# A change to a kernel

A Trainium2 kernel in Tile. Each change is traced through the code before it is run; then its result is given, and at the end why.

## The reference

~~~python
import jax
import jax.numpy as jnp
from jax import lax
import numpy as np
D_MODEL = 1024
BATCH = 1
SEQ = 2048
DEPTH = 1
N_MIXERS = 2
N_HEADS = 16
HEAD_DIM = D_MODEL // N_HEADS
KV_LATENT = D_MODEL // 4
IDX_HEADS = 8
IDX_DIM = 64
TOPK_MAX = 256
Q_BLOCK = 128
POOL_WINDOWS = (2, 4, 8, 16)
POOL_GROUPS = len(POOL_WINDOWS)
POOL_GROUP_DIM = D_MODEL // POOL_GROUPS
D_FF = -(-(8 * D_MODEL) // (3 * 256)) * 256
Q_COLS = N_HEADS * HEAD_DIM
QIDX_COLS = IDX_HEADS * IDX_DIM
A_IN_DIM = Q_COLS + KV_LATENT + QIDX_COLS + IDX_DIM + IDX_HEADS
N_A_LAYERS = (DEPTH + N_MIXERS - 1) // N_MIXERS
N_B_LAYERS = DEPTH // N_MIXERS
DEEPNORM_ALPHA = (2 * DEPTH) ** 0.25
DEEPNORM_BETA = (8 * DEPTH) ** -0.25
LN_EPS = 1e-5
RMS_EPS = 1e-6
kernel_name = 'hybrid_dsa_pool_deepnorm'
def alibi_slopes(n_heads):
    return jnp.exp2(-8.0 * jnp.arange(1, n_heads + 1, dtype=jnp.float32) / n_heads)
def layer_norm(x, g, b):
    xf = x.astype(jnp.float32)
    mu = jnp.mean(xf, axis=-1, keepdims=True)
    var = jnp.mean(jnp.square(xf - mu), axis=-1, keepdims=True)
    y = (xf - mu) * lax.rsqrt(var + LN_EPS)
    return (y * g.astype(jnp.float32) + b.astype(jnp.float32)).astype(x.dtype)
def rms_norm(x, g):
    xf = x.astype(jnp.float32)
    y = xf * lax.rsqrt(jnp.mean(jnp.square(xf), axis=-1, keepdims=True) + RMS_EPS)
    return (y * g.astype(jnp.float32)).astype(x.dtype)
def to_blocks(t, n_blocks):
    t = t.reshape((t.shape[0], n_blocks, Q_BLOCK) + t.shape[2:])
    return jnp.swapaxes(t, 0, 1)
def sparse_indexer_attention(h, w_in, w_uk, w_uv, kv_norm_g, w_o):
    bsz, seq, _ = h.shape
    topk = min(TOPK_MAX, seq // 4)
    n_blocks = seq // Q_BLOCK
    proj = h @ w_in
    offs = [Q_COLS, Q_COLS + KV_LATENT, Q_COLS + KV_LATENT + QIDX_COLS,
            Q_COLS + KV_LATENT + QIDX_COLS + IDX_DIM]
    q, c_kv, q_idx, k_idx, w_idx = jnp.split(proj, offs, axis=-1)
    q = q.reshape(bsz, seq, N_HEADS, HEAD_DIM)
    c_kv = rms_norm(c_kv, kv_norm_g)
    q_lat = jnp.einsum('blhd,hcd->blhc', q, w_uk) * (HEAD_DIM ** -0.5)
    q_idx = q_idx.reshape(bsz, seq, IDX_HEADS, IDX_DIM) * (IDX_DIM ** -0.5)
    w_idx = w_idx * (IDX_HEADS ** -0.5)
    slopes = alibi_slopes(N_HEADS)
    key_pos = jnp.arange(seq, dtype=jnp.int32)
    q_pos = key_pos.reshape(n_blocks, Q_BLOCK)
    def block(args):
        ql, qi, wi, qp = args
        rel = jax.nn.relu(jnp.einsum('bqhd,bsd->bqhs', qi, k_idx))
        score = jnp.einsum('bqh,bqhs->bqs', wi, rel).astype(jnp.float32)
        causal = key_pos[None, :] <= qp[:, None]
        score = jnp.where(causal[None], score, -jnp.inf)
        _, sel = lax.top_k(score, topk)
        valid = sel <= qp[None, :, None]
        c_sel = jax.vmap(lambda cb, ib: cb[ib])(c_kv, sel)
        logits = jnp.einsum('bqhc,bqkc->bhqk', ql, c_sel).astype(jnp.float32)
        dist = (qp[None, :, None] - sel).astype(jnp.float32)
        logits = logits - slopes[None, :, None, None] * dist[:, None]
        logits = jnp.where(valid[:, None], logits, -jnp.inf)
        p = jax.nn.softmax(logits, axis=-1).astype(c_sel.dtype)
        return jnp.einsum('bhqk,bqkc->bqhc', p, c_sel)
    o_lat = lax.map(block, (to_blocks(q_lat, n_blocks), to_blocks(q_idx, n_blocks),
                            to_blocks(w_idx, n_blocks), q_pos))
    o_lat = jnp.swapaxes(o_lat, 0, 1).reshape(bsz, seq, N_HEADS, KV_LATENT)
    o = jnp.einsum('blhc,hcd->blhd', o_lat, w_uv).reshape(bsz, seq, Q_COLS)
    return o @ w_o
def multiscale_pool_mixer(h, w_in, w_grp, scale, w_o):
    bsz, seq, _ = h.shape
    u = (h @ w_in).reshape(bsz, seq, POOL_GROUPS, POOL_GROUP_DIM)
    uf = u.astype(jnp.float32)
    cs = jnp.concatenate([jnp.zeros_like(uf[:, :1]), jnp.cumsum(uf, axis=1)], axis=1)
    end = jnp.arange(1, seq + 1, dtype=jnp.int32)[:, None]
    win = jnp.array(POOL_WINDOWS, dtype=jnp.int32)[None, :]
    start = jnp.maximum(end - win, 0)
    count = (end - start).astype(jnp.float32)
    g_idx = jnp.arange(POOL_GROUPS, dtype=jnp.int32)[None, :]
    mean = (cs[:, 1:] - cs[:, start, g_idx]) / count[None, :, :, None]
    pooled = (mean - uf).astype(h.dtype)
    y = jnp.einsum('blgc,gcd->blgd', pooled, w_grp).reshape(bsz, seq, D_MODEL) * scale
    return y @ w_o
def swiglu_ffn(h, w_gu, w_down):
    gate, up = jnp.split(h @ w_gu, 2, axis=-1)
    return (jax.nn.silu(gate) * up) @ w_down
def setup_inputs(seed: int = 0) -> dict:
    key = jax.random.key(seed)
    ks = jax.random.split(key, 17)
    nrm = jax.random.normal
    f32 = jnp.float32
    d = D_MODEL
    return {
        'x': nrm(ks[0], (BATCH, SEQ, d), f32),
        'a_w_in': nrm(ks[1], (N_A_LAYERS, d, A_IN_DIM), f32) * d ** -0.5,
        'a_w_uk': nrm(ks[2], (N_A_LAYERS, N_HEADS, KV_LATENT, HEAD_DIM), f32) * KV_LATENT ** -0.5,
        'a_w_uv': nrm(ks[3], (N_A_LAYERS, N_HEADS, KV_LATENT, HEAD_DIM), f32) * KV_LATENT ** -0.5,
        'a_kv_norm_g': 1.0 + 0.02 * nrm(ks[4], (N_A_LAYERS, KV_LATENT), f32),
        'a_w_o': nrm(ks[5], (N_A_LAYERS, Q_COLS, d), f32) * (Q_COLS ** -0.5) * DEEPNORM_BETA,
        'b_w_in': nrm(ks[6], (N_B_LAYERS, d, d), f32) * d ** -0.5,
        'b_w_grp': nrm(ks[7], (N_B_LAYERS, POOL_GROUPS, POOL_GROUP_DIM, POOL_GROUP_DIM), f32) * POOL_GROUP_DIM ** -0.5,
        'b_scale': 1.0 + 0.1 * nrm(ks[8], (N_B_LAYERS, d), f32),
        'b_w_o': nrm(ks[9], (N_B_LAYERS, d, d), f32) * (d ** -0.5) * DEEPNORM_BETA,
        'f_w_gu': nrm(ks[10], (DEPTH, d, 2 * D_FF), f32) * d ** -0.5,
        'f_w_down': nrm(ks[11], (DEPTH, D_FF, d), f32) * (D_FF ** -0.5) * DEEPNORM_BETA,
        'ln_mix_g': 1.0 + 0.02 * nrm(ks[12], (DEPTH, d), f32),
        'ln_mix_b': 0.02 * nrm(ks[13], (DEPTH, d), f32),
        'ln_ffn_g': 1.0 + 0.02 * nrm(ks[14], (DEPTH, d), f32),
        'ln_ffn_b': 0.02 * nrm(ks[15], (DEPTH, d), f32),
    }
def reference(x, a_w_in, a_w_uk, a_w_uv, a_kv_norm_g, a_w_o, b_w_in, b_w_grp, b_scale, b_w_o,
              f_w_gu, f_w_down, ln_mix_g, ln_mix_b, ln_ffn_g, ln_ffn_b):
    h = x
    for i in range(DEPTH):
        j = i // N_MIXERS
        if i % N_MIXERS == 0:
            mix = sparse_indexer_attention(h, a_w_in[j], a_w_uk[j], a_w_uv[j], a_kv_norm_g[j], a_w_o[j])
        else:
            mix = multiscale_pool_mixer(h, b_w_in[j], b_w_grp[j], b_scale[j], b_w_o[j])
        h = layer_norm(DEEPNORM_ALPHA * h + mix, ln_mix_g[i], ln_mix_b[i])
        h = layer_norm(DEEPNORM_ALPHA * h + swiglu_ffn(h, f_w_gu[i], f_w_down[i]), ln_ffn_g[i], ln_ffn_b[i])
    return h
_drawn_inputs = setup_inputs
def setup_inputs(seed=0):
    import zlib
    import numpy as np
    out = dict(_drawn_inputs(seed))
    spreads = {}
    factors = {'a_kv_norm_g': 8.0,
     'ln_mix_g': 2.771,
     'ln_ffn_g': 8.252,
     'ln_ffn_b': 8.229,
     'ln_mix_b': 6.164}
    for name, (base, spread) in spreads.items():
        noise = np.random.default_rng([zlib.crc32(name.encode()), seed]).standard_normal(out[name].shape)
        drawn = base * np.exp(spread * noise) if base else spread * noise
        out[name] = jnp.asarray(drawn.astype(out[name].dtype))
    for name, factor in factors.items():
        out[name] = (out[name] * factor).astype(out[name].dtype)
    return out
~~~

## The kernel

This version passes the check below. Parts that the changes do not touch are left out, as marked.

~~~python
# ... lines 1 to 6 stand in the diff
from concourse import mybir
from concourse.masks import make_identity
F32 = mybir.dt.float32
F32R = mybir.dt.float32r
F16 = mybir.dt.float16
BF16 = mybir.dt.bfloat16
I32 = mybir.dt.int32
U16 = mybir.dt.uint16
I16 = mybir.dt.int16
I8 = mybir.dt.int8
AF = mybir.ActivationFunctionType
ALU = mybir.AluOpType
AX = mybir.AxisListType
PSUM = bass.MemoryType.PSUM
DRAM = bass.MemoryType.DRAM
P = 128
D = 1024
T = 2048
KT = D // P
H = 16
HD = 64
NPAIR = H // 2
C = 256
IH = 8
TOPK = 256
DFF = 2816
NFF = DFF // P
NB = T // P
QUART = 512
NQUART = T // QUART
BPQ = QUART // P
ALPHA = 2.0 ** 0.25
NEG = -1.0e30
OFF_Q, OFF_C, OFF_QI, OFF_KI, OFF_WI = 0, 1024, 1280, 1792, 1856
WCOLS = 1056
XB = 8
NSM, NAQ, NPT = 14, 2, 4
PIECES, AHEAD = {1: 2, 2: 2}, {1: 2, 2: 1}
EARLY = 0, 5, 8
NEV, NRL, NRAW = 3, 2, 2
# ... lines 47 to 52 stand in the diff
    return [(0, n)] if n <= 512 else [(0, 512), (512, n - 512)]
def wide(n):
    if n == 640:
        c = 384
    elif n <= 1024:
        return [(0, n)]
    else:
        c = {1152: 768, 1280: 768, 1408: 896, 1536: 768, 1664: 768, 1792: 896}.get(n, 1024)
    return [(0, c), (c, n - c)]
def trunk(tc, x, w_in, w_uk, w_uv, kv_g, w_o, w_gu, w_down, lm_g, lm_b, lf_g, lf_b, out, stop=99):
    nc = tc.nc
    store = nc.scalar
    es = ExitStack()
    cst = es.enter_context(tc.tile_pool(name="cst", bufs=1))
    dram = es.enter_context(tc.tile_pool(name="dram", bufs=1, space=DRAM))
    class Banks:
        def __init__(self, name, **tags):
            self.tags = tags
            self.name = name
        def __enter__(self):
            self.cm = tc.tile_pool(name=self.name, bufs=1, space=PSUM, reuse_waits="tile")
            self.pool = self.cm.__enter__()
            return self
        def __exit__(self, *a):
            return self.cm.__exit__(*a)
        def __call__(self, tag):
            n, w = self.tags[tag]
            return self.pool.tile([P, 512 * w], F32, name=tag, tag=tag, bufs=n)
    ident = cst.tile([P, P], F32, name="ident")
    make_identity(nc, ident)
    phalf = cst.tile([P, BPQ], F32, name="phalf")
# ... lines 84 to 98 stand in the diff
    ks = dram.tile([NPAIR, 2, P, T], F32, name="ks")
    vs = dram.tile([T, D], F32, name="vs")
    os_ = dram.tile([NPAIR, P, T], F32, name="os_")
    rsd = dram.tile([NB, H, P], F32, name="rsd")
    hs = dram.tile([T, D], F32, name="hs")
    ht = [dram.tile([KT, P, QUART], F32, name=f"ht{q}") for q in range(NQUART)]
    gs = [dram.tile([NFF // 2, P, T // 2], F32, name=f"gs{i}") for i in range(7)]
    wkv = dram.tile([4, 2, P, D], F32, name="wkv")
    xs = dram.tile([NQUART, KT, 2, P, QUART], F32, name="xs")
    class Two:
        def __init__(self, first, second):
            self.first, self.second = first, second
        def tile(self, shape, dt, **k):
            return (self.first if k.get("tag") in ("wh", "wl", "wr", "hx01", "hx11", "s2", "s3") else self.second).tile(shape, dt, **k)
    def f(ap):
        return ap.bitcast(F32)
    def col(t, i):
        return t[:, i:i + 1]
    def split_lo(lo, src, hi, eng=None):
        (eng or nc.vector).tensor_tensor(out=lo, in0=src, in1=f(hi), op=ALU.subtract)
    def rsqrt_small(pool, var, eps, scale, tag, w=1, eng=nc.vector):
        v, y, t, z = (pool.tile([P, w], F32, name=tag + c, tag=tag + c, bufs=3) for c in "vytz")
        eng.tensor_scalar(out=v, in0=var, scalar1=scale, scalar2=eps, op0=ALU.mult, op1=ALU.add)
        nc.gpsimd.tensor_tensor(out=y, in0=v, in1=phalf[:, :w], op=ALU.pow)
        if w == 1:
            nc.vector.scalar_tensor_tensor(t, y, v, y, op0=ALU.mult, op1=ALU.mult)
        else:
            eng.tensor_tensor(out=t, in0=y, in1=y, op=ALU.mult)
            eng.tensor_tensor(out=t, in0=t, in1=v, op=ALU.mult)
        eng.tensor_scalar(out=t, in0=t, scalar1=-0.5, scalar2=1.5, op0=ALU.mult, op1=ALU.add)
        eng.tensor_tensor(out=z, in0=t, in1=y, op=ALU.mult)
        return z
    def wview(t, dims):
        n = int(np.prod(dims))
        pat = {2: "p (a b) -> p a b", 3: "p (a b c) -> p a b c"}[len(dims)]
        return t[:, :n].rearrange(pat, **dict(zip("abc", dims)))
    def load_split(pool, tag, dims, loads, nraw=NRAW, nhi=NHI, nlo=NLO, cols=WCOLS):
        raw = pool.tile([P, cols], F32, name=tag + "raw", tag=tag + "raw", bufs=nraw)
        hi = pool.tile([P, cols], F32R, name=tag + "hi", tag=tag + "hi", bufs=nhi)
        lo = pool.tile([P, cols], F32R, name=tag + "lo", tag=tag + "lo", bufs=nlo)
# ... lines 139 to 141 left out
        nc.gpsimd.tensor_scalar(out=hi[:, :n], in0=raw[:, :n], scalar1=1.0, scalar2=1.0, op0=ALU.mult, op1=ALU.mult)
        split_lo(lo[:, :n], raw[:, :n], hi[:, :n], nc.gpsimd)
        return wview(hi, dims), wview(lo, dims)
    def transposed(pool, bk, tag, src, t0, bufs, natbufs=2, nat=None, spill=None):
        his, los = [], []
        for kt in range(KT):
            if nat is not None:
                if kt % 4 == 0:
                    for a in range(BPQ):
                        nc.sync.dma_start(out=nat[a][:, kt * P:(kt + 4) * P], in_=src[t0 + a * P:t0 + (a + 1) * P, kt * P:(kt + 4) * P])
                xn = [nat[a][:, kt * P:(kt + 1) * P] for a in range(BPQ)]
            else:
                xt = pool.tile([P, BPQ, P], F32, name=tag + "n", tag=tag + "n", bufs=natbufs)
                nc.sync.dma_start(out=xt, in_=src[t0:t0 + QUART, kt * P:(kt + 1) * P].rearrange("(a p) c -> p a c", p=P))
                xn = [xt[:, a, :] for a in range(BPQ)]
            tp = bk("tp")
            for a in range(BPQ):
# ... lines 159 to 179 left out
    def mm3(o, terms):
        n = len(terms)
        for i, (lh, ll, rh, rl) in enumerate(terms):
# ... lines 183 to 197 left out
    def kv_weights():
        for i, w in enumerate((w_uk, w_uv)):
            u3 = w.rearrange("h (kt p) d -> p kt h d", p=P)
            for g in range(2):
                raw, hi, lo = S[7 + g][:, :D], S[9][:, :D].bitcast(F32R), S[10][:, :D].bitcast(F32R)
# ... lines 203 to 210 left out
        lo = pp.tile([P, WCOLS], F32R, name="wlo", tag="wlo", bufs=NLO)
# ... lines 212 to 214 left out
    def evac(pe, o, scale, dst, tok):
        hi, lo = (pe.tile([P, QUART], F32R, name=t, tag=t, bufs=NEV) for t in ("evh", "evl"))
        nc.scalar.activation(hi, o, AF.Copy, scale=scale)
        nc.vector.scalar_tensor_tensor(lo, o, scale, f(hi), op0=ALU.mult, op1=ALU.subtract)
# ... lines 219 to 226 left out
    def index_part(pp, pq, pe, bk, st, t):
        t0 = t * QUART
        tok = slice(t0, t0 + QUART)
        n0 = 8 if t == 1 else 12
        xx = transposed(pp, bk, "x", x, t0, XB, nat=[S[b] for b in range(n0, n0 + 4)], spill=xs[t] if t in (1, 2) else None)
        xh, xl = xx
        kst = st["kst"]
# ... lines 234 to 243 left out
        halves = [load_split(pp, "w", (4, C + IH), [
# ... lines 245 to 248 left out
        st["ct"] = cth, ctl
        cs = []
        ss = pq.tile([P, BPQ], F32, name="ss", tag="ss", bufs=2)
        for a in range(BPQ):
            sl = slice(a * P, (a + 1) * P)
            cb = bk("mm")
            mm3(cb[:, :C + IH], [(xh[k][:, sl], xl[k][:, sl], halves[k // 4][0][:, k % 4, :], halves[k // 4][1][:, k % 4, :]) for k in range(KT)])
# ... lines 256 to 258 left out
            nc.gpsimd.tensor_scalar(out=st["wi"][t * BPQ + a], in0=c[:, C:C + IH], scalar1=float(np.float32(IH ** -0.5)), scalar2=1.0, op0=ALU.mult, op1=ALU.mult)
            sq = pq.tile([P, C], F32, name="sq", tag="cn", bufs=2)
            nc.scalar.activation(sq, c[:, :C], AF.Square, accum_out=col(ss, a))
        rs = rsqrt_small(pq, ss, 1e-6, 1.0 / C, "rms", BPQ, nc.gpsimd)
        for a in range(BPQ):
            sl = slice(a * P, (a + 1) * P)
            cn = pq.tile([P, C], F32, name="cn", tag="cn", bufs=2)
            nc.vector.scalar_tensor_tensor(cn, cs[a][:, :C], col(rs, a), st["gb"], op0=ALU.mult, op1=ALU.mult)
# ... lines 267 to 269 left out
            tv = tp[:, :2 * P].rearrange("p (k q) -> p k q", k=2)
            nc.scalar.copy(cth[:, :, sl], tv)
            split_lo(ctl[:, :, sl], tv, cth[:, :, sl])
        return xx
    def scores(pq, bk, st, b):
        q0 = b * P
        wi = st["wi"][b]
        for h in range(IH):
# ... lines 278 to 283 left out
            for (w0, wn) in wide((b + 1) * P):
                o = bk("sc")
                for (s0, n) in chunks(wn):
                    for c in range(2):
                        nc.tensor.matmul(o[:, s0:s0 + n], lhsT=qd[:, c, h % 4, :], rhs=st["kst"][:, w0 + s0:w0 + s0 + n], start=(c == 0), stop=(c == 1))
                rl = pq.tile([P, 1024], F32, name="rl", tag="rl", bufs=NRL)
                nc.scalar.activation(rl[:, :wn], o[:, :wn], AF.Relu)
                sv = S[b][:, w0:w0 + wn]
                if h == 0:
                    nc.vector.tensor_scalar(out=sv, in0=rl[:, :wn], scalar1=wi[:, 0:1], scalar2=0.0, op0=ALU.mult, op1=ALU.add)
                else:
                    nc.vector.scalar_tensor_tensor(sv, rl[:, :wn], wi[:, h:h + 1], sv, op0=ALU.mult, op1=ALU.add)
        dg = S[b][:, q0:q0 + P]
        nc.gpsimd.affine_select(out=dg, in_=dg, pattern=[[-1, P]], compare_op=ALU.is_ge, fill=NEG, base=0, channel_multiplier=1)
    def heads_part(pp, pe, bk, t, xx):
        t0 = t * QUART
        tok = slice(t0, t0 + QUART)
        if xx is None:
            xx = reloaded(pp, "x", xs[t], XB)
        for j in range(NPAIR):
            o = proj_tile(pp, bk, xx, [(lambda v: v, w3[:, :, j * P:(j + 1) * P])])
            evac(pe, o, 0.125, qs[j], tok)
    def kv_part(pp, pe, bk, st, t):
        t0 = t * QUART
        tok = slice(t0, t0 + QUART)
        cth, ctl = st["ct"]
        for g in range(2):
            wh, wl = kv_load(pp, g)
            for jj in range(4):
                o = bk("mm")
                w2 = slice(2 * jj, 2 * jj + 2)
                mm3(o, [(wh[:, k, w2, :], wl[:, k, w2, :], cth[:, k, :], ctl[:, k, :]) for k in range(2)])
                evac(pe, o, 1.0, ks[4 * g + jj], tok)
        for g in range(2):
            wh, wl = kv_load(pp, 2 + g)
            for a in range(BPQ):
                sl = slice(a * P, (a + 1) * P)
                o = bk("mm")
                mm3(o, [(cth[:, k, sl], ctl[:, k, sl], wh[:, k, :, :], wl[:, k, :, :]) for k in range(2)])
                ve = pe.tile([P, 512], F32, name="ve", tag="evl", bufs=NEV)
                nc.scalar.copy(ve, o)
# ... lines 325 to 382 stand in the diff
            for i, b in enumerate(blocks):
                L = (b + 1) * P
                junk = tk.tile([P, T], I8, name="jv", tag="jv", bufs=1)
                nc.vector.tensor_scalar(out=junk[:, :L], in0=data(b), scalar1=col(tv, i), scalar2=lim - (L - TOPK),
                                        op0=ALU.is_lt, op1=ALU.add, accum_out=col(cnt, i))
# ... lines 388 to 407 stand in the diff
        sgn, neq, r = (small(tk, "s" + k) for k in ("sgn", "neq", "r"))
        s = tk.tile([P, T], I8, name="s", tag="v16", bufs=2)
        u = tk.tile([P, T], I8, name="u", tag="v16", bufs=2)
        nc.scalar.activation(s[:, :L], S[b], AF.Sign, bias=thr, scale=-1.0, accum_out=sgn)
        nc.scalar.activation(u[:, :L], s[:, :L], AF.Square, accum_out=neq)
        nc.vector.tensor_tensor(out=r, in0=neq, in1=sgn, op=ALU.subtract)
        nc.vector.tensor_scalar(out=r, in0=r, scalar1=0.5, scalar2=-float(TOPK), op0=ALU.mult, op1=ALU.add)
        ft = tk.tile([P, T], F32, name="ft", tag="big", bufs=2)
        nc.vector.tensor_tensor_scan(ft[:, :L], one.broadcast_to([P, L]), u[:, :L], r, op0=ALU.add, op1=ALU.subtract)
        nc.vector.scalar_tensor_tensor(ft[:, :L], s[:, :L], -4096.0, ft[:, :L], op0=ALU.mult, op1=ALU.subtract)
        o0 = T - P - b * P
        nc.vector.scalar_tensor_tensor(S[b], ft[:, :L], 1.0e30, kd[:, o0:o0 + L], op0=ALU.mult, op1=ALU.min)
    def attention(ak, ap, apb, bk, qlo, nk, bnd, early, between={}):
        nw = 2 if nk > bnd else 1
        sums_ = sums[b_ // BPQ] if (b_ := qlo // P) == 12 else ak.tile([P, (nk - qlo) // P, H], F32, name=f"sums{b_}")
        sums[b_ // BPQ] = sums_
        ng = (nk - qlo) // 256
        first, second = range(ng // 2), range(ng // 2, ng)
        tasks = [(j, first) for j in range(early)] + [(j, second) for j in range(early)] + [(j, range(ng)) for j in range(early, NPAIR)]
        work = [(i, j, g, g == groups[0], qlo + 256 * (groups[-1] + 1)) for i, (j, groups) in enumerate(tasks) for g in groups]
        keys, live, chained = {}, [0], []
        pcopy = nc.scalar.copy if nk < T else nc.any.tensor_copy
        def pe(ins):
            if chained:
                tc.keep_in_program_order(ins)
        def task(i, j, nkt):
            if i in between:
                between[i]()
            mark["pair"] = tc.cur_priority
            kk, vv = [], []
            for i, (k0, k1) in enumerate([(0, min(bnd, nkt)), (bnd, nkt)][:nw]):
                pool, n = (apb, "b") if i else (ak, "a")
                kk.append([])
                for e in range(2):
                    kt_ = pool.tile([P, 1024], F32R, name="kk" + n, tag="kk" + n, bufs=4)
# ... lines 443 to 445 left out
            for i, (k0, k1) in enumerate([(0, min(bnd, nkt)), (bnd, nkt)][:nw]):
# ... lines 447 to 451 left out
        class Group:
            def __init__(self, i, j, g, new, nkt):
                self.i, self.j, self.g, self.new, self.nkt = i, j, g, new, nkt
                self.q0 = qlo + g * 256
                self.b0 = self.q0 // P
                self.steps = (self.b0 + 2) // 2
# ... lines 458 to 460 left out
            def logits(self):
                j, g, b0, pr = self.j, self.g, self.b0, self.pr
# ... lines 463 to 467 left out
                for e in range(2):
                    slope = float(np.float32(2.0 ** (-8.0 * (2 * j + e + 1) / H)))
# ... lines 470 to 473 left out
                    for i in range(2):
                        L = (b0 + i + 1) * P
                        pr[e, i] = []
                        for wi_, (w0, wn) in enumerate([(0, min(L, bnd)), (bnd, L - bnd)][:nw]):
                            sm = ap.tile([P, 1024], F32, name="sm", tag="sm", bufs=NSM)
                            nc.gpsimd.tensor_scalar(out=sm[:, :wn], in0=S[b0 + i][:, w0:w0 + wn], scalar1=slope, scalar2=1.0, op0=ALU.mult, op1=ALU.mult)
# ... lines 480 to 486 left out
                            for (s0, n) in [(0, first), (first, wn - first)][:1 + (wn > first)]:
                                for c in range(2):
                                    pe(nc.tensor.matmul(o[:, s0:s0 + n], lhsT=qd[:, c, i * P:(i + 1) * P], rhs=kk[wi_][e][:, s0:s0 + n], start=(c == 0), stop=(c == 1)))
                            nc.vector.tensor_tensor_reduce(out=sm[:, :wn], in0=o, in1=sm[:, :wn], scale=-1.0, scalar=mx[:, i, 0:1] if wi_ else 3.0e38,
                                                           op0=ALU.add, op1=ALU.min, accum_out=mx[:, i, wi_:wi_ + 1])
                            if (i, wi_) == (1, nw - 1):
                                for i_ in range(2):
                                    for w_, (_, n, sm) in enumerate(pr[e, i_]):
                                        nc.scalar.activation(sm[:, :n], sm[:, :n], AF.Exp, bias=mx[:, i_, nw - 1:nw], scale=-1.0, accum_out=su[:, i_, e, w_:w_ + 1])
                                if nw == 2 and e == 1:
                                    nc.vector.tensor_reduce(out=total, in_=su, axis=AX.X, op=ALU.add)
                            self.ready = (e, i, wi_) == (1, 1, nw - 1)
# ... lines 499 to 504 left out
            def turned(self, s):
                out = []
                for kb in (2 * s, 2 * s + 1):
                    i0 = 1 if kb == self.b0 + 1 else 0
# ... lines 509 to 518 left out
            def values(self, turned):
                for kb, i0, n, pt in turned:
                    if kb == 0:
                        self.ob = bk("oc")
                    for e in range(2):
                        pe(nc.tensor.matmul(self.ob[e * HD:(e + 1) * HD, i0 * P:256], lhsT=self.vv[kb][:, e * HD:(e + 1) * HD],
                                            rhs=pt[:, e * n:(e + 1) * n], start=(kb == 0), stop=(kb == self.b0 + 1)))
                if kb == self.b0 + 1:
# ... lines 527 to 536 left out
        for n, grp in enumerate(todo):
            while not grp.ready:
                piece()
            for s in range(grp.steps):
                now = grp.turned(s)
                chained.append(1)
                for _ in range(PIECES[nw]):
# ... lines 544 to 546 left out
                behind = lambda grp=grp, now=now: grp.values(now)
        behind()
    def inverse_sums(pool, bk, b0, b1):
        n = (b1 - b0) * H
        rs = pool.tile([P, P], F32, name="u1", tag="u1", bufs=1)
        nc.vector.reciprocal(rs[:, :n], sums[b0 // BPQ].rearrange("p b h -> p (b h)"))
# ... lines 553 to 555 left out
        store.dma_start(out=rsd[b0:b1].rearrange("b h t -> (b h) t"), in_=rs[:n])
# ... lines 557 to 561 left out
    def layer_norm(pool, parts, gt, bt, tag, st=None, left=1, fast=False):
        w = D // 2
        if st is None:
            st = pool.tile([P, 2, 6], F32, name=tag + "st", tag=tag + "st", bufs=2)
            nc.vector.bn_stats(st[:, 0, :], parts[0])
        nc.vector.bn_stats(st[:, left, :], parts[left])
        mv = pool.tile([P, 2], F32, name=tag + "mv", tag=tag + "mv", bufs=2)
        nc.vector.bn_aggr(mv, st.rearrange("p a b -> p (a b)"))
        rs = rsqrt_small(pool, mv[:, 1:2], 1e-5, 1.0, tag)
        if fast:
            for i, r in enumerate(parts):
                nc.vector.scalar_tensor_tensor(r, r, mv[:, 0:1], gt[:, i * w:(i + 1) * w], op0=ALU.subtract, op1=ALU.mult)
            for i, r in enumerate(parts):
                nc.vector.scalar_tensor_tensor(r, r, rs, bt[:, i * w:(i + 1) * w], op0=ALU.mult, op1=ALU.add)
            return
        nmr = pool.tile([P, 1], F32, name=tag + "nm", tag=tag + "nm", bufs=2)
        nc.vector.scalar_tensor_tensor(nmr, mv[:, 0:1], -1.0, rs, op0=ALU.mult, op1=ALU.mult)
        for i, r in enumerate(parts):
            cs = slice(i * w, (i + 1) * w)
            nc.scalar.activation(r, r, AF.Identity, bias=nmr, scale=rs)
            nc.vector.tensor_tensor(out=r, in0=r, in1=gt[:, cs], op=ALU.mult)
            (nc.vector if i else nc.gpsimd).tensor_tensor(out=r, in0=r, in1=bt[:, cs], op=ALU.add)
# ... lines 584 to 589 left out
    def out_proj(fw, pools, bk):
# ... lines 591 to 611 left out
        def load(b):
            rows = slice(b * P, (b + 1) * P)
            parts = []
            for k in range(2):
# ... lines 616 to 625 left out
                nc.gpsimd.tensor_tensor(out=raw, in0=raw, in1=inv, op=ALU.mult)
# ... lines 627 to 630 left out
        def norm(b, os2):
            rows = slice(b * P, (b + 1) * P)
            r = [fe.tile([P, 512], F32, name="r", tag="cc", bufs=NCC) for n in range(2)]
            for n in range(2):
                cs = slice(n * 512, (n + 1) * 512)
                nc.sync.dma_start(out=r[n], in_=x[rows, cs])
                nc.vector.scalar_tensor_tensor(r[n], r[n], ALPHA, os2[n], op0=ALU.mult, op1=ALU.add)
# ... lines 638 to 641 left out
        def turn(b, r):
            for n in range(2):
# ... lines 644 to 648 left out
                store.dma_start(out=ht[b // BPQ][4 * n:4 * n + 4, :, b % BPQ * P:(b % BPQ + 1) * P].rearrange("k p t -> p k t"), in_=rt)
        gt = None
        for grp in [range(FIRST)] + [[b] for b in range(FIRST, NB)]:
# ... lines 652 to 663 left out
            else:
                in_ = [load(b) for b in grp]
            os2 = [[bk("mm") for n in range(2)] for b in grp]
            if len(grp) > 1:
                order = [(k, i, n) for k in range(KT) for i in range(FIRST) for n in range(2)]
            elif grp[0] == NB - 1:
# ... lines 670 to 679 left out
            if len(grp) > 1:
# ... lines 681 to 683 left out
            pending = [(b, norm(b, os2[i])) for i, b in enumerate(grp)]
# ... lines 685 to 687 left out
    def token_parts(fe, fp, half):
        parts = [[None] * 4 for _ in range(7)]
# ... lines 690 to 696 left out
        def sub(o, a, b):
            nc.vector.tensor_tensor(out=o, in0=a, in1=b, op=ALU.subtract)
        xs_ = {}
        def load(k, n, kt):
            v = fe.tile([P, QUART], F32, name="hx", tag=f"hx{k}{n}", bufs=2 if n else 4)
            nc.sync.dma_start(out=v, in_=ht[2 * half + n][4 * k + kt])
# ... lines 703 to 723 left out
    def weight_parts(fe, tag, src):
# ... lines 725 to 732 left out
        for i, v in enumerate((a11, a12, s2, s3, a22, s1, s4)):
            if i == 2:
                tt(s1, a21, a22, ALU.add)
                tt(s2, s1, a11, ALU.subtract)
            elif i == 3:
                tt(s3, a11, a21, ALU.subtract)
            elif i == 6:
                tt(s4, a12, s2, ALU.subtract)
# ... lines 741 to 745 left out
    def products(fe, fp, bk, wp_, hp, done, between):
# ... lines 747 to 752 left out
        def tt(o, a, b, op=ALU.add):
# ... lines 754 to 758 left out
        for _ in between:
# ... lines 760 to 762 left out
        done(1, 0, tt(tmp("cc", NCC), u3, prod(4), ALU.subtract))
# ... lines 764 to 769 left out
    def gate_up(fe, fp, bk, before):
        g3 = w_gu.rearrange("(kt p) c -> p kt c", p=P)
        for half in range(2):
            more = token_parts(fe, fp, half)
            hp = next(more)
            if half == 0:
                more = itertools.chain(more, before)
            for q in range(NFF // 2):
# ... lines 778 to 782 left out
                def up(m, n, c):
                    nc.vector.tensor_tensor(out=c, in0=c, in1=sil[m, n], op=ALU.mult)
                    g[m, n] = c
                def keep(i, c):
                    store.dma_start(out=gs[i][q, :, half * QUART:(half + 1) * QUART], in_=c)
                n = half * NFF + 2 * q
                products(fe, fp, bk, weight_parts(fe, "wr2" if n else "wr", g3[:, :, c0:c0 + 2 * P]), hp, gate, more)
                products(fe, fp, bk, weight_parts(fe, "wr", g3[:, :, DFF + c0:DFF + c0 + 2 * P]), hp, up, more)
                s1, s2, s4 = (fe.tile([P, QUART], F32, name="cc", tag="cc", bufs=NCC) for _ in range(3))
                for i, c in ((0, g[0, 0]), (1, g[1, 0]), (3, g[1, 1])):
                    keep(i, c)
                for i, o, a, b, op in ((4, s1, g[0, 1], g[1, 1], ALU.add), (6, g[0, 1], g[0, 0], g[0, 1], ALU.subtract),
                                       (5, s2, s1, g[0, 0], ALU.subtract), (2, s4, g[1, 0], s2, ALU.subtract)):
# ... lines 796 to 798 left out
    def down(fe, dp, bk):
        NK = NFF // 2
        NT = NB // 2
        gt, bt = ln_consts(dp, lf_g, lf_b, "lf")
        tag_u3 = ["s1", "s2", "s3", "u1", "u2", "u3"]
        t1, b22, st = {}, {}, {}
        def tile_(tag, bufs, dt=F32):
# ... lines 806 to 812 left out
        def weights(i, k):
# ... lines 814 to 817 left out
            if i == 5:
                b11, b12 = quadrant(tile_("hx01", 2), k, 0, 0), quadrant(tile_("hx11", 2), k, 0, 1)
                b22[k] = quadrant(dp.tile([P, 512], F32, name=f"b22{k}"), k, 1, 1)
                t1[k] = tt(dp.tile([P, 512], F32, name=f"t1{k}", tag=f"t1{k}"), b12, b11, ALU.subtract)
                return tt(b12, b22[k], t1[k], ALU.subtract)
            if i == 6:
                b12 = quadrant(tile_("hx01", 2), k, 0, 1)
                return tt(b12, b22[k], b12, ALU.subtract)
            if i == 4:
                return t1[k]
            if i == 3:
                b21, t2 = quadrant(tile_("hx01", 2), k, 1, 0), tt(tile_("hx11", 2), b22[k], t1[k], ALU.subtract)
                return tt(t2, t2, b21, ALU.subtract)
# ... lines 831 to 864 left out
        def rows(half, i):
            b = i + (i // BPQ + half) * BPQ
            return slice(b * P, (b + 1) * P)
        def residual(o, half, i, n):
            r = dp.tile([P, 512], F32, name="hr", tag="hr", bufs=2)
            nc.sync.dma_start(out=r, in_=hs[rows(half, i), n * 512:(n + 1) * 512])
            nc.vector.scalar_tensor_tensor(o, r, ALPHA, o, op0=ALU.mult, op1=ALU.add)
        def stats(half, i, y):
            st[half, i] = dp.tile([P, 2, 6], F32, name=f"st{half}{i}")
            nc.vector.bn_stats(st[half, i][:, half, :], y)
        def finish(half, i, y0, y1):
            layer_norm(dp, [y0, y1], gt, bt, "l2", st[half, i], 1 - half, half == 0 and i in FASTD)
            for n, y in enumerate((y0, y1)):
                store.dma_start(out=out[rows(half, i), n * 512:(n + 1) * 512], in_=y)
# ... lines 879 to 883 left out
        c11 = [tt(tile_("cc", NCC) if i < NCC else dp.tile([P, 512], F32, name=f"dc{i}"), p[i], u[i], ALU.add) for i in range(NT)]
# ... lines 885 to 888 left out
        for i in range(NT):
            tt(u[i], p[i], u[i], ALU.add)
        p = product(6)
        c21 = [tt(tile_(tag_u3[i], 1) if i < 6 else dp.tile([P, 512], F32, name=f"dv{i}"), p[i], u[i], ALU.add) for i in range(NT)]
# ... lines 893 to 896 left out
        for i in range(NT):
            nc.scalar.copy(c22[i], p[i])
            tt(u[i], p[i], u[i], ALU.add)
        for i in range(NT):
            tt(c22[i], c22[i], c21[i], ALU.add, nc.gpsimd)
# ... lines 902 to 906 left out
        for i in range(NT):
            tt(c21[i], c21[i], p[i], ALU.subtract)
# ... lines 909 to 912 left out
        for nb in LAST:
# ... lines 914 to 927 left out
            for c in range(nb):
                i = i0 + c
                tt(u[i], p[c], u[i], ALU.add)
# ... lines 931 to 937 left out
        for n in names:
            opened.pop(n).__exit__(None, None, None)
    opened = {}
    sbp = pool("sbp", "right")
    s1p = pool("s1p")
    tk = pool("tk")
    s0p = pool("s0p")
    S = {}
    for b in range(NB):
        S[b] = (s0p if b < 8 else s1p if b < 12 else sbp).tile([P, (b + 1) * P], F32, name=f"S{b}")
    kd = tk.tile([P, T], F16, name="kd")
    with later():
        kdi = S[NB - 5].bitcast(I32)
        for k in range(2):
            nc.gpsimd.iota(kdi[:, :T // 2], pattern=[[1, T // 2]], base=k * T // 2 - (T - P), channel_multiplier=-1)
            nc.vector.tensor_copy(kd[:, k * T // 2:(k + 1) * T // 2], kdi[:, :T // 2])
        for b in range(2):
            o0 = T - P - b * P
            L = (b + 1) * P
            nc.vector.tensor_copy(S[b], kd[:, o0:o0 + L])
            dg = S[b][:, b * P:L]
            nc.gpsimd.affine_select(out=dg, in_=dg, pattern=[[-1, P]], compare_op=ALU.is_ge, fill=NEG, base=0, channel_multiplier=1)
    with Banks("psb", big=(2, 2)) as big:
        pe = pool("pe")
        pp = pool("pp")
        pq = pool("pq", "right")
        with Banks("psp", tp=(2, 1), mm=(2, 1)) as sml:
            bk = lambda tag: big("big") if tag == "sc" else sml(tag)
            st = {"gb": pq.tile([P, C], F32, name="gb"), "kst": pq.tile([P, T], F32R, name="kst"),
                  "wi": [pq.tile([P, IH], F32, name=f"wi{b}") for b in range(NB)]}
            nc.sync.dma_start(out=st["gb"], in_=kv_g[0:1, :].broadcast_to([P, C]))
            done = {}
            for what, t in ((o[0], int(o[1])) for o in ORDER):
                if what == "i":
                    done[t] = index_part(pp, pq, pe, bk, st, t)
# ... lines 973 to 979 stand in the diff
                elif what == "w":
                    kv_weights()
                elif what == "k":
                    kv_part(pp, pe, bk, st, t)
                else:
                    heads_part(pp, pe, bk, t, done[t] if t in (0, 3) else None)
        close("pq", "pp")
        ak = pool("ak", "right")
        ap = pool("ap", "right")
        fw = None
        with Banks("psa", tp=(3, 1), oc=(1, 1)) as sml:
            bk = lambda tag: big("big") if tag == "mm" else sml(tag)
            if stop > 1:
                def rest():
                    with later():
                        topk_rest(tk, ((8, 4), (12, 4)))
                attention(ak, ap, None, bk, 0, 1024, 1024, EARLY[0], {REST: rest})
                inverse_sums(ak, bk, 0, 8)
            close("pe", "s0p")
            apb = pool("apb", "right")
            if stop > 2:
                attention(ak, ap, apb, bk, 1024, 1536, 768, EARLY[1])
                inverse_sums(ak, bk, 8, 12)
            close("tk", "s1p")
            fw = pool("fw")
            if stop > 3:
                attention(ak, ap, apb, bk, 1536, 2048, 1024, EARLY[2])
    if stop > 4:
        with Banks("psf", mm=(6, 1), tp=(2, 1)) as bk:
            pools = []
            wo_ = out_proj(fw, pools, bk)
            next(wo_)
            close("apb", "ap", "ak", "sbp")
            pools += [pool("fe"), pool("wp")]
            fe = Two(fw, pools[0])
# ... lines 1015 to 1028 left out
def program(stop=99):
    import concourse.bacc as bacc
    nc = bacc.Bacc("TRN2", target_bir_lowering=False, num_devices=1)
    shapes = dict(x=(T, D), a_w_in=(D, 1864), a_w_uk=(H, C, HD), a_w_uv=(H, C, HD), a_kv_norm_g=(1, C), a_w_o=(D, D),
                  f_w_gu=(D, 2 * DFF), f_w_down=(DFF, D), ln_mix_g=(1, D), ln_mix_b=(1, D), ln_ffn_g=(1, D), ln_ffn_b=(1, D))
    aps = [nc.dram_tensor("in_" + k, shapes[k], F32, kind="ExternalInput").ap() for k in _INS]
    out = nc.dram_tensor("out_0", (T, D), F32, kind="ExternalOutput").ap()
# ... lines 1036 to 1038 left out
def kernel(**inputs):
    from concourse.bass_utils import run_bass_kernel_spmd
# ... lines 1041 to 1043 left out
    return r.results[0]["out_0"].reshape(1, T, D)
~~~

## The check

Each version is built for the chip and then run in the instruction-level simulator with its race detector on. The run must end, and the outputs must be finite and agree with the reference within bounds. A version can fail by a data race, a semaphore race, a deadlock, NaN or inf, wrong values, a read of memory that it has not written, or a refusal by the build. The simulator fills memory that was never written with NaN and refuses most reads of bytes that still belong to an earlier tile. Tile gives a tile its slot at its first write; tiles of one tag take their slots in the order in which the code first writes them, while other ready work may be reordered; a deadlock over slots is found when the kernel is built. The race detector takes semaphore waits and drains, with what follows from them, as order. Queue order serves between TensorE's matmuls and transposes, except in the row-tile case below; on another engine it does not order a compute instruction's write after an earlier compute instruction's read, whatever the distance. It also counts as data races, when nothing orders them, two engines on one PSUM bank and 32-partition quadrant, reads included; two matmuls from different row tiles of one tiling mode into one bank and quadrant; and two Pool instructions in which different Q7 cores both read or both write the same 16 partitions, the cores being counted from each operand's start partition. A wait on an engine's compute instruction covers its earlier compute instructions. Most reads of SBUF or PSUM bytes last written under another tensor's name are refused, padding included.

## Change 1, to the kernel above

~~~diff
--- before.py
+++ after.py
@@ -1,6 +1,7 @@
 import itertools
 import math
 from contextlib import ExitStack
+from statistics import NormalDist
 import numpy as np
 import concourse.bass as bass
 import concourse.tile as tile
@@ -47,6 +48,7 @@
 NHI, NLO = 2, 2
 NCS = 4
 ORDER = "i0 w0 k0 h0 i1 k1 i2 f0 k2 i3 k3 h3 h2 h1".split()
+ROUNDS = 9
 BITS = {0: ([2], [3]), 1: ([4, 5], [6, 7]), 2: ([8, 9], [10, 11]), 3: ([12, 13], [14, 15])}
 def chunks(n):
     assert n <= 1024 and n != 640
@@ -84,15 +86,25 @@
     nc.vector.memset(phalf, -0.5)
     one = cst.tile([P, 1], F32, name="one")
     nc.vector.memset(one, 1.0)
-    mid, top = (cst.tile([P, 1], F32, name=n) for n in ("mid", "top"))
-    nc.gpsimd.memset(mid, 1.5 - 2.0 ** -17)
-    nc.gpsimd.memset(top, 1.75 - 2.0 ** -17)
+    half = cst.tile([P, BPQ], F32, name="half")
+    nc.gpsimd.memset(half, 0.5)
     it8 = cst.tile([P, 8], F32, name="it8")
     for i in range(8):
-        nc.gpsimd.memset(it8[:, i:i + 1], float(i + 1))
+        nc.gpsimd.memset(it8[:, i:i + 1], float(TOPK - 1 - i))
     lima = cst.tile([P, NB], F32, name="lima")
     for b in range(NB):
         nc.gpsimd.memset(lima[:, b:b + 1], float(2 * TOPK - 1 - (b + 1) * P))
+    rowi = cst.tile([P, 1], I32, name="rowi")
+    rowf = cst.tile([P, 1], F32, name="rowf")
+    zrow = cst.tile([P, NB], F32, name="zrow")
+    nc.gpsimd.iota(rowi, pattern=[[0, 1]], base=0, channel_multiplier=1)
+    nc.gpsimd.tensor_copy(rowf, rowi)
+    for b in range(2, NB):
+        z0, z1 = (NormalDist().inv_cdf(1.0 - (TOPK - 0.5) / n) for n in (b * P + (21 if b == 2 else 1), (b + 1) * P))
+        nc.gpsimd.tensor_scalar(out=zrow[:, b:b + 1], in0=rowf, scalar1=(z1 - z0) / (P - 1), scalar2=z0, op0=ALU.mult, op1=ALU.add)
+    steps = cst.tile([P, ROUNDS + 1], F32, name="steps")
+    for i in range(ROUNDS + 1):
+        nc.gpsimd.memset(steps[:, i:i + 1], -2.0 * 0.3 / 2 ** i)
     sums = {3: cst.tile([P, 4, H], F32, name="sums3")}
     qis = dram.tile([2, IH * HD, T], F32, name="qis")
     qs = dram.tile([NPAIR, 2, P, T], F32, name="qs")
@@ -325,58 +337,57 @@
                 store.dma_start(out=vs[t0 + a * P:t0 + (a + 1) * P, g * 512:(g + 1) * 512], in_=ve)
     def small(tk, tag, dt=F32, m=1, bufs=2):
         return tk.tile([P, m], dt, name=tag, tag=tag, bufs=bufs)
-    rank = cst.tile([P, NB], F32, name="rank")
+    above = cst.tile([P, NB], F32, name="above")
     thr = cst.tile([P, NB], F32, name="thr")
-    def topk_bits(tk, grp, act):
-        n = len(grp)
-        every = grp + act
-        cnt, g, tv = (small(tk, k, F32, n) for k in ("cnt", "g", "t"))
-        t = {b: col(tv, i) for i, b in enumerate(grp)}
-        for b in act:
-            t[b] = small(tk, "ta", F32, 1, 4)
-        last = (grp[-1] + 1) * P
-        lim = float(last - 2 * TOPK)
-        def halves(b):
-            v = S[b].bitcast(I16).rearrange("p (l two) -> p l two", two=2)
-            return v[:, :, 1], S[b].bitcast(U16).rearrange("p (l two) -> p l two", two=2)[:, :, 0]
-        for b in every:
-            L = (b + 1) * P
-            m = tk.tile([P, T], I32, name="m", tag="big", bufs=2)
-            si = S[b].bitcast(I32)
-            nc.vector.tensor_scalar(out=m[:, :L], in0=si, scalar1=31, scalar2=0x7fffffff, op0=ALU.arith_shift_right, op1=ALU.bitwise_and)
-            nc.vector.tensor_tensor(out=si, in0=si, in1=m[:, :L], op=ALU.bitwise_xor)
-        search(tk, grp, lim, cnt, g, tv, lambda b: halves(b)[0], -0.5, 16384.0)
-        for b in act:
-            nc.gpsimd.memset(t[b], -0.5)
-        step = 16384.0
-        for _ in range(16):
+    def topk_near(tk, grp, act):
+        every = sorted(grp + act)
+        b0, n = every[0], len(every)
+        mv, sg, t0 = tk.tile([P, n, 2], F32, name="mv", tag="mv", bufs=2), small(tk, "sg", F32, n), small(tk, "t0", F32, n)
+        for i, b in enumerate(every):
+            s6 = small(tk, "s6", F32, 6)
+            nc.vector.bn_stats(s6, S[b][:, :min(512, b * P)])
+            nc.vector.bn_aggr(mv[:, i, :], s6)
+        nc.gpsimd.tensor_tensor(out=sg, in0=mv[:, :, 1], in1=half[:, :n], op=ALU.pow)
+        nc.gpsimd.tensor_tensor(out=t0, in0=zrow[:, b0:b0 + n], in1=sg, op=ALU.mult)
+        nc.gpsimd.tensor_tensor(out=t0, in0=t0, in1=mv[:, :, 0], op=ALU.add)
+        st, t = {}, {b: col(t0, i) for i, b in enumerate(every)}
+        for i, b in enumerate(every):
+            st[b] = small(tk, "st", F32, ROUNDS + 1, 4)
+            nc.gpsimd.tensor_scalar(out=st[b], in0=steps, scalar1=col(sg, i), scalar2=3.0 if b == 2 else 1.0, op0=ALU.mult, op1=ALU.mult)
+        m = len(grp)
+        lim = float((grp[-1] + 1) * P - TOPK)
+        cnt, g = small(tk, "cnt", F32, m), small(tk, "g", F32, m)
+        for r in range(ROUNDS):
+            for i, b in enumerate(grp):
+                L = (b + 1) * P
+                junk = tk.tile([P, T], I8, name="jv", tag="jv", bufs=1)
+                nc.vector.tensor_scalar(out=junk[:, :L], in0=S[b], scalar1=t[b], scalar2=lim - (L - TOPK),
+                                        op0=ALU.is_lt, op1=ALU.add, accum_out=col(cnt, i))
+            nc.vector.tensor_scalar(out=g, in0=cnt, scalar1=lim + 0.5, scalar2=0.5 if r < ROUNDS - 1 else 1.0, op0=ALU.is_gt, op1=ALU.subtract)
+            for i, b in enumerate(grp):
+                nc.vector.scalar_tensor_tensor(t[b], col(g, i), col(st[b], r), t[b], op0=ALU.mult, op1=ALU.add)
             for b in act:
                 L = (b + 1) * P
                 junk = tk.tile([P, T], I8, name="ja", tag="ja", bufs=1)
                 ca, ga = small(tk, "ca", F32, 1, 4), small(tk, "ga", F32, 1, 4)
-                nc.scalar.activation(junk[:, :L], halves(b)[0], AF.Sign, bias=t[b], scale=-1.0, accum_out=ca)
+                nc.scalar.activation(junk[:, :L], S[b], AF.Sign, bias=t[b], scale=-1.0, accum_out=ca)
                 nc.scalar.activation(ga, ca, AF.Sign, bias=lima[:, b:b + 1], scale=1.0)
-                nc.scalar.activation(t[b], ga, AF.Identity, bias=t[b], scale=-step)
-            step /= 2
-        m8 = {}
+                nc.scalar.activation(t[b], ga, AF.Identity, bias=t[b], scale=col(st[b], r + 1))
         for b in every:
             L = (b + 1) * P
-            lo = tk.tile([P, T], F32, name="lo", tag="big", bufs=2)
-            nc.gpsimd.tensor_scalar(out=lo[:, :L], in0=halves(b)[1], scalar1=2.0 ** -16, scalar2=1.0, op0=ALU.mult, op1=ALU.add)
-            nc.vector.scalar_tensor_tensor(S[b], halves(b)[0], t[b], lo[:, :L], op0=ALU.subtract, op1=ALU.add)
+            far = tk.tile([P, T], F32, name="far", tag="big", bufs=2)
             junk = tk.tile([P, T], I8, name="ja", tag="ja", bufs=1)
-            half, below, above, up = (small(tk, k, F32, 1, 4) for k in ("half", "below", "above", "up"))
-            nc.scalar.activation(junk[:, :L], S[b], AF.Sign, bias=mid, scale=-1.0, accum_out=below)
-            nc.scalar.activation(half, below, AF.Sign, bias=lima[:, b:b + 1], scale=1.0)
-            nc.scalar.activation(up, half, AF.Identity, bias=top, scale=-0.25)
-            junk = tk.tile([P, T], I8, name="ja", tag="ja", bufs=1)
-            nc.scalar.activation(junk[:, :L], S[b], AF.Sign, bias=up, scale=-1.0, accum_out=above)
-            nc.vector.scalar_tensor_tensor(lo[:, :L], S[b], up, S[b], op0=ALU.is_lt, op1=ALU.mult)
-            m8[b] = small(tk, "m8", F32, 8, 4)
-            nc.vector.max(out=m8[b], in_=lo[:, :L])
-            nc.vector.tensor_scalar(out=col(rank, b), in0=above, scalar1=0.5, scalar2=TOPK - 0.5 * L, op0=ALU.mult, op1=ALU.add)
-            hit = small(tk, "hit", F32, 8, 2)
-            nc.vector.scalar_tensor_tensor(hit, it8, col(rank, b), m8[b], op0=ALU.is_equal, op1=ALU.mult, accum_out=col(thr, b))
+            minus = small(tk, "minus", F32, 1, 2)
+            if b in act:
+                nc.scalar.activation(minus, t[b], AF.Identity, bias=col(st[b], ROUNDS), scale=-1.0)
+            else:
+                nc.scalar.activation(minus, t[b], AF.Copy, scale=-1.0)
+            nc.scalar.activation(far[:, :L], S[b], AF.Relu, bias=minus, scale=1.0)
+            nc.scalar.activation(junk[:, :L], far[:, :L], AF.Sign, accum_out=col(above, b))
+            nc.vector.scalar_tensor_tensor(far[:, :L], far[:, :L], -1.0e30, S[b], op0=ALU.mult, op1=ALU.add)
+            m8, hit = small(tk, "m8", F32, 8, 2), small(tk, "hit", F32, 8, 2)
+            nc.vector.max(out=m8, in_=far[:, :L])
+            nc.vector.scalar_tensor_tensor(hit, it8, col(above, b), m8, op0=ALU.is_equal, op1=ALU.mult, accum_out=col(thr, b))
     def search(tk, blocks, lim, cnt, g, tv, data, start, step):
         nc.vector.memset(tv, start)
         for _ in range(16):
@@ -388,20 +399,46 @@
             nc.vector.tensor_scalar(out=g, in0=cnt, scalar1=lim, scalar2=0.5, op0=ALU.is_gt, op1=ALU.subtract)
             nc.vector.scalar_tensor_tensor(tv, g, -2.0 * step, tv, op0=ALU.mult, op1=ALU.add)
             step /= 2
+    def topk_bits(tk, b0, n):
+        cnt, g, tv = (small(tk, k, F32, BPQ) for k in ("cnt2", "g2", "tv"))
+        cnt, g, tv = cnt[:, :n], g[:, :n], tv[:, :n]
+        lim = float((b0 + n) * P - 2 * TOPK)
+        blocks = range(b0, b0 + n)
+        def halves(b):
+            v = S[b].bitcast(I16).rearrange("p (l two) -> p l two", two=2)
+            return v[:, :, 1], S[b].bitcast(U16).rearrange("p (l two) -> p l two", two=2)[:, :, 0]
+        for b in blocks:
+            L = (b + 1) * P
+            m = tk.tile([P, T], I32, name="m", tag="big", bufs=2)
+            si = S[b].bitcast(I32)
+            nc.vector.tensor_scalar(out=m[:, :L], in0=si, scalar1=31, scalar2=0x7fffffff, op0=ALU.arith_shift_right, op1=ALU.bitwise_and)
+            nc.vector.tensor_tensor(out=si, in0=si, in1=m[:, :L], op=ALU.bitwise_xor)
+        search(tk, blocks, lim, cnt, g, tv, lambda b: halves(b)[0], -0.5, 16384.0)
+        for i, b in enumerate(blocks):
+            L = (b + 1) * P
+            lo = tk.tile([P, T], F32, name="lo", tag="big", bufs=2)
+            nc.vector.tensor_scalar(out=lo[:, :L], in0=halves(b)[1], scalar1=2.0 ** -16, scalar2=1.0, op0=ALU.mult, op1=ALU.add)
+            nc.vector.scalar_tensor_tensor(S[b], halves(b)[0], col(tv, i), lo[:, :L], op0=ALU.subtract, op1=ALU.add)
+        search(tk, blocks, lim, cnt, g, thr[:, b0:b0 + n], lambda b: S[b], 1.5 - 2.0 ** -17, 0.25)
     def topk_rest(tk, groups):
-        worst = small(tk, "worst", F32, 1)
-        nc.vector.tensor_reduce(out=worst, in_=rank[:, groups[0][0]:groups[-1][0] + groups[-1][1]], axis=AX.X, op=ALU.max)
+        b0, b1 = groups[0][0], groups[-1][0] + groups[-1][1]
+        ge, ok = small(tk, "ge", F32, 8, 1)[:, :b1 - b0], small(tk, "ok", F32, 8, 1)[:, :b1 - b0]
+        nc.vector.tensor_scalar(out=ge, in0=above[:, b0:b1], scalar1=float(TOPK - 8), scalar2=1.0, op0=ALU.is_ge, op1=ALU.mult)
+        nc.vector.scalar_tensor_tensor(ok, above[:, b0:b1], float(TOPK - 1), ge, op0=ALU.is_le, op1=ALU.mult)
+        least = small(tk, "least", F32, 1)
+        nc.vector.tensor_reduce(out=least, in_=ok, axis=AX.X, op=ALU.min)
         row = tk.tile([P, T], I8, name="jr", tag="ja", bufs=1)[0:1].bitcast(F32)[:, :P]
-        nc.sync.dma_start(out=row, in_=worst)
+        nc.sync.dma_start(out=row, in_=least)
+        all_ = tk.tile([1, 1], F32, name="all", tag="all", bufs=1)
         wi_ = tk.tile([1, 1], I32, name="worsti", tag="worsti", bufs=1)
-        nc.vector.tensor_reduce(out=wi_, in_=row, axis=AX.X, op=ALU.max)
+        nc.vector.tensor_reduce(out=all_, in_=row, axis=AX.X, op=ALU.min)
+        nc.vector.tensor_scalar(out=wi_, in0=all_, scalar1=-8.0, scalar2=9.0, op0=ALU.mult, op1=ALU.add)
         w = nc.vector.value_load(wi_, min_val=1, max_val=TOPK)
         with tc.If(w > 8):
-            cnt, g = small(tk, "cnt2", F32, NB), small(tk, "g2", F32, NB)
-            for b0, n in groups:
-                search(tk, range(b0, b0 + n), float((b0 + n) * P - 2 * TOPK), cnt[:, :n], g[:, :n], thr[:, b0:b0 + n], lambda b: S[b], 1.5 - 2.0 ** -17, 0.25)
-        for b0, n in groups:
-            for b in range(b0, b0 + n):
+            for g0, n in groups:
+                topk_bits(tk, g0, n)
+        for g0, n in groups:
+            for b in range(g0, g0 + n):
                 select(tk, b, col(thr, b))
     def select(tk, b, thr):
         L = (b + 1) * P
@@ -973,7 +1010,7 @@
                     for b in range(max(2, t * BPQ), (t + 1) * BPQ):
                         scores(pq, bk, st, b)
                     with later():
-                        topk_bits(tk, *BITS[t])
+                        topk_near(tk, *BITS[t])
                 elif what == "f":
                     with later():
                         topk_rest(tk, ((2, 2), (4, 4)))
~~~

### Trace

1. Hunks in order.
 - Import of `NormalDist`; constant `ROUNDS = 9`.
 - cst pool: `mid`, `top` go. `half`, `rowi`, `rowf`, `zrow`, `steps` arrive, and `it8` becomes 255..248.
 - `rank` becomes `above`. `topk_bits` is replaced by `topk_near`, with new tk tags `mv sg t0 s6 st minus`.
 - The old bit search becomes `topk_bits(tk, b0, n)` on VectorE, called inside `tc.If`.
 - `topk_rest` gets a new condition with tags `ge ok least all`. The call site now names `topk_near`.

2. Constants. `zrow[:, b:b + 1]` is written for b = 2..15. Readers take `zrow[:, b0:b0 + n]` with b0 = 2, 4, 8, 12 and n = 2, 4, 4, 4, so columns 0 and 1 stay unread. `inv_cdf` needs an argument in (0, 1). For b = 2 the n values are 277 and 384, giving 1 - 255.5/277 = 0.078 and 0.335; for b = 15 they are 1921 and 2048, giving about 0.867 and 0.875. All legal. `rowi` is an int32 iota and `rowf` its copy; both operands are SBUF, so Pool may touch them. `half` has 4 columns and n never exceeds 4.

3. Does the new trunk-level `half` clash with other names? `gate_up`, `token_parts`, `rows` and `residual` use `half` as a loop variable or parameter of their own function. No printed trunk-level line rebinds it.

4. Statistics. `S[b][:, :min(512, b * P)]` takes 256 columns at b = 2, 384 at b = 3 and 512 from b = 4. The diagonal block with -1e30 starts at column b*P, so it never enters the mean. `bn_stats` gives 6 values and `bn_aggr` fills `mv[:, i, :]`, both entries. Every i of `every` is written before the strided reads `mv[:, :, 1]` and `mv[:, :, 0]`. The variance is non-negative, so power 0.5 gives no NaN.

5. VectorE search, grp [4, 5], b = 4, L = 640: lim = 768 - 256 = 512 and scalar2 = 512 - 384 = 128. cnt = below + 128, tested against 512.5, which means below >= 385, or at most 255 entries at or above t. Then g = +0.5 and `st` column 0 is -0.6 sg, so t falls by 0.3 sg; otherwise it rises by that. Round 4 moves 0.3/16 sg. In round 8 g is 0 or -1: t stays, or rises by 0.6/256 = 0.3/128 sg, the distance back to the previous upper bound. The final t is an upper bound when the value is bracketed.

6. ScalarE search, b = 6, L = 896: lima = 511 - 896 = -385. ca = below - above, so ca + lima = 511 - 2*above, positive at above <= 255. The step uses `col(st[b], r + 1)` = -0.3/2^r sg, and r = 8 reads column 9 of 10, in bounds. `minus` = -t + st[9] = -(t + 0.3/256 sg), again the upper bound. The [P,1] operands of scale and bias are what ACTIVATE takes, as the Trainium skill states under ScalarE's free affine.

7. Selection of the threshold. `far` = relu(S - t), and `above` counts positive entries. Then far * -1e30 + S: entries at or below t keep S exactly. Entries above become about -1e22 at a difference of 1e-8 and about -1e31 at 10, all finite. Masked entries remain -1e30. If above = 255, `it8[0]` matches and m8[0] is the 256th largest; if above = 248, `it8[7]` matches and m8[7] is also the 256th. Row 0 of b = 2 has 257 valid keys, so 256 - above real keys remain below t. The negative thr now possible is a sum of one value and zeros, so its sign does no harm.

8. What if the estimate misses? Total reach is about 0.6 sg, or 1.8 sg at b = 2. Final spacing at b = 15 is 0.00234 sg; density about 0.206 * 2048 gives roughly one key per interval, so above is normally 255 or a little less. Outside 248..255, `ge` or the `is_le` factor gives 0, `least` is 0, and wi = 9 enters `tc.If(w > 8)`. Otherwise wi = 1. Both lie within 1..256. `above[:, b0:b1]` covers 2..7 or 8..15, columns all written by then. So a miss changes the path, not the answer.

9. The fallback. `topk_near` never writes S, so the original scores are there for the xor map. `topk_bits` for (12, 4): lim = 2048 - 512 = 1536 and scalar2 for b = 12 is 1536 - 1408 = 128, the same form as the old search. `search` overwrites thr fully by memset and 16 rounds. `select` needs only S and thr in one ordering, and both paths give that: raw scores with a raw thr, or mapped keys with a mapped thr. Sign(thr - S) counts masked entries as below in both.

10. Races. `t0` columns are updated by VectorE for grp and by ScalarE for act. They are distinct bytes, and Tile makes the semaphores for shared tiles. The removed block held Pool's `lo` and memsets; its replacement reads S from VectorE and ScalarE only, and those reads precede the S write in `select` through tracked dependences. Pool ops on `sg`, `t0`, `st` all span 128 partitions from partition 0, so each core keeps its own lanes. No PSUM operand appears. That suspicion closes.

11. Slots. `st` has 4 buffers and a call makes at most 4 tiles, held until the block's `minus` at the latest; the next call's tiles wait only on earlier code. `far` uses `big` with 2 buffers, one live per block. `m8` and `hit` have 2 and live inside one iteration. `ja` holds one tile: its round uses end before the final loop takes it, and `jr` comes later. In the If, `m`, `lo`, `jv` are consumed in order on one engine. No cycle.

12. Space. tk loses about 24 small slots plus 128 B from narrower `cnt2` and `g2`, 896 B; it gains about 23 slots, 736 B. cst gains about 160 B net (`half` 32, `rowi` 32, `rowf` 32, `zrow` 64, `steps` 64, minus 64). The phases holding tk come out level; the later phases carry 160 B more, and their total cannot be formed from the printed lines.

13. Weighing. No certain fault was met. The riskiest new access is the use of m8 by rank; it is closed by the `ge`/`ok` test leading to `with tc.If(w > 8)`, with S still unmodified. What remains is the small cst growth in later phases and build details of the conditional with more tiles inside. The forecast is a pass.

Verdict before the run: it passes the check (chance of passing: 80 in 100).

### Result

The version passed the check.

## Why change 1 passed

A near version produced NaN or inf:

~~~text
NonfiniteError: far_894 has 5706 nonfinite elements, 11.60888671875%
~~~

From that version to this one:

~~~diff
--- before.py
+++ after.py
@@ -385,5 +385,5 @@
             nc.scalar.activation(far[:, :L], S[b], AF.Relu, bias=minus, scale=1.0)
             nc.scalar.activation(junk[:, :L], far[:, :L], AF.Sign, accum_out=col(above, b))
-            nc.vector.scalar_tensor_tensor(far[:, :L], far[:, :L], -3.0e38, S[b], op0=ALU.mult, op1=ALU.add)
+            nc.vector.scalar_tensor_tensor(far[:, :L], far[:, :L], -1.0e30, S[b], op0=ALU.mult, op1=ALU.add)
             m8, hit = small(tk, "m8", F32, 8, 2), small(tk, "hit", F32, 8, 2)
             nc.vector.max(out=m8, in_=far[:, :L])
~~~

The place most easily broken is the push-down of scores above the threshold: `nc.vector.scalar_tensor_tensor(far[:, :L], far[:, :L], -1.0e30, S[b], op0=ALU.mult, op1=ALU.add)`. `far` holds relu(S - t), and the product must stay inside fp32, whose largest finite value is about 3.4e38.

With -1.0e30 the product overflows only past a difference of about 3.4e8. A difference of 1e-8 still becomes -1e22, far below any real score. Masked entries have `far` = 0 and keep -1e30.

The near version used -3.0e38, so every difference above about 1.13 gave -inf. The message fits: 5706 of 49152 is 11.60888671875%, and 49152 is 128 × 384. That is `far[:, :L]` for b = 2. The constant is the only line that differs.

The deciding rule here, no nonfinite elements in `far`, comes from the check and the message; the range is that of fp32.

The answer stays exact because `it8` picks the 256th key only for counts 248 to 255. Any other count makes `ok` 0 and `wi_` 9, and `with tc.If(w > 8)` runs the full search on an unmodified S. Whether that branch was taken is not shown.

On a chip. No chip run of this version is shown, and a pass in the simulator leaves that open.

The trace in hindsight. Step 7 decided it: it multiplied the difference by the constant at both ends, "all finite", which is the near version's fault.

One count there is false: "256 - above real keys remain below t". Row 0 of b = 2 has 257 valid keys, so 257 - above remain, or 2 at above = 255. The rank pick still holds.

Step 13 names "the use of m8 by rank" as riskiest; the near run shows the multiplier beside it breaking.

The pass settles the doubts over space and the build of the conditional from steps 12 and 13. Step 3 relied on printed lines only, with parts of `gate_up` and `token_parts` left out.

To carry over. Where a change masks entries by multiplying a data-dependent difference by a huge constant, check both ends: the largest difference times the constant must stay below about 3.4e38, and the smallest must still fall below every real candidate.
